# A change to a kernel

A Trainium2 kernel in raw Bass for eight cores. Each change is traced through the code before it is run; then its result is given, and at the end why.

## The inputs

From the reference program:

~~~python
D_MODEL = 1024
BATCH = 1
SEQ = 2048
DEPTH = 1
CHUNK = 64
N_META = 16
MIX_WIDTH = D_MODEL
ATTN_WIDTH = MIX_WIDTH // 2
POOL_WIDTH = MIX_WIDTH - ATTN_WIDTH
HEAD_DIM = 64
N_HEADS = ATTN_WIDTH // HEAD_DIM
POOL_WINDOWS = (2, 4, 8, 16)
N_POOL_GROUPS = len(POOL_WINDOWS)
POOL_GROUP_DIM = POOL_WIDTH // N_POOL_GROUPS
IN_WIDTH = 3 * ATTN_WIDTH + N_HEADS + POOL_WIDTH
D_FF = 128 * int(round(8 * D_MODEL / 3 / 128))
CONV_WIDTH = 3
Q_BLOCK = 128
EPS = 1e-6
NEG_BIG = -1e30
kernel_name = "hybrid_fox_pool_convffn_block"
_drawn_inputs = setup_inputs
def setup_inputs(seed: int = 0) -> dict:
    key = jax.random.key(seed)
    ks = jax.random.split(key, 16)
    f32 = jnp.float32
    n = lambda k, shape, s: (jax.random.normal(k, shape, f32) * s)
    return {
        "x": n(ks[0], (BATCH, SEQ, D_MODEL), 1.0),
        "meta_tokens": n(ks[1], (N_META, D_MODEL), 1.0),
        "norm1_g": 1.0 + n(ks[2], (DEPTH, D_MODEL), 0.02),
        "w_in": n(ks[3], (DEPTH, D_MODEL, IN_WIDTH), D_MODEL ** -0.5),
        "b_f": 3.0 + n(ks[4], (DEPTH, N_HEADS), 0.5),
        "w_pool": n(ks[5], (DEPTH, N_POOL_GROUPS, POOL_GROUP_DIM, POOL_GROUP_DIM), POOL_GROUP_DIM ** -0.5),
        "pool_scale": 1.0 + n(ks[6], (DEPTH, POOL_WIDTH), 0.1),
        "w_out": n(ks[7], (DEPTH, MIX_WIDTH, D_MODEL), MIX_WIDTH ** -0.5),
        "norm2_g": 1.0 + n(ks[8], (DEPTH, D_MODEL), 0.02),
        "w_up": n(ks[9], (DEPTH, D_MODEL, 2 * D_FF), D_MODEL ** -0.5),
        "conv_w": n(ks[10], (DEPTH, CONV_WIDTH, 2 * D_FF), CONV_WIDTH ** -0.5),
        "conv_b": n(ks[11], (DEPTH, 2 * D_FF), 0.01),
        "w_down": n(ks[12], (DEPTH, D_FF, D_MODEL), D_FF ** -0.5),
        "normf_g": 1.0 + n(ks[13], (D_MODEL,), 0.02),
    }
def setup_inputs(seed=0):
    import zlib
    import numpy as np
    out = dict(_drawn_inputs(seed))
    spreads = {}
    factors = {'meta_tokens': 2.872, 'norm1_g': 4.256, 'norm2_g': 4.548, 'conv_b': 8.0, 'normf_g': 2.741}
    for name, (base, spread) in spreads.items():
        noise = np.random.default_rng([zlib.crc32(name.encode()), seed]).standard_normal(out[name].shape)
        drawn = base * np.exp(spread * noise) if base else spread * noise
        out[name] = __import__('jax').numpy.asarray(drawn.astype(out[name].dtype))
    for name, factor in factors.items():
        out[name] = (out[name] * factor).astype(out[name].dtype)
    return out
~~~

## The kernel

This version passes the check below. Parts that the changes do not touch are left out, as marked.

~~~python
from contextlib import ExitStack
import concourse.bass as bass
from concourse import mybir
ALU = mybir.AluOpType
ACT = mybir.ActivationFunctionType
AX_X = mybir.AxisListType.X
F32 = mybir.dt.float32
F32R = mybir.dt.float32r
CORES = 8
P = 128
D = 1024
KT = D // P
SEQ = 2048
META = 16
L = META + SEQ
# ... lines 16 to 22 left out
FF = 2688
FT = FF // P
EPS = 1e-6
NEG = -1e30
SCALE = float(HD) ** -0.5
OWN = SEQ // CORES
HALO = 2
QN = OWN + HALO
REACH = 16
UN = QN + REACH
BLOCKS = (TILES - 1) // 2
KC = 416
KEY_BLOCKS = [(c, min(KC, L - c)) for c in range(0, L, KC)]
VH = AW // 2 + HEADS // 2
VD = HD + 1
PASSES = (("hi", "hi"), ("hi", "lo"), ("lo", "hi"))
SMALL = {}
# ... lines 40 to 52 left out
AT = {item: i for i, item in enumerate(STREAM)}
# ... lines 54 to 66 left out
def before(slot, i, first=0):
# ... lines 68 to 74 left out
def step_splits(j):
    first = AT["gate", 0] + AHEAD if j == 0 else AT["gate", j - 1] + AHEAD + 3
# ... lines 77 to 81 left out
def block_cols(b):
    first = block_tiles(b)[0]
    return frames(first)[0], sum(frames(t)[1] for t in block_tiles(b))
# ... lines 85 to 89 left out
MAX_ORDER = list(range(1, TILES)) + [0]
SLAG = 3
PROBS = 6
NS = TILES
MAX_HALVES = [[x for x in range(NS) if 1 + x * 21 // NS == half] for half in range(2 * NS)]
TURN_AT, SPREAD_AT = 12, 14
COPY_AT = {0: (1, 4), 1: (2, 4), 2: (4, 1), 3: (4, 4), 4: (6, 1), 5: (6, 4), 6: (7, 4)}
INV_AT = {0: (3, NS - 1), 1: (5, NS - 1), 2: (7, 1)}
# ... lines 98 to 105 stand in the diff
FIRST_TURN, FIRST_SPREAD = (2, 5), (3, 1)
# ... lines 107 to 112 stand in the diff
class Pair:
    def __init__(self, hi, lo):
        self.hi, self.lo = hi, lo
    def part(self, name):
        return self.hi if name == "hi" else self.lo
def encoder_block(nc, i_, out):
    with ExitStack() as ctx:
        def sb(name, shape, dt=F32, at=ctx):
            return at.enter_context(nc.sbuf_tensor(name, shape, dt))
        def sem(name):
            return ctx.enter_context(nc.semaphore(name))
        def pair(name, shape, at=ctx):
            return Pair(sb(name + "_hi", shape, F32R, at), sb(name + "_lo", shape, F32R, at))
# ... lines 126 to 134 stand in the diff
        halves = sb("halves", [P, P])
        run_first = [sb(f"run_first{e}", [P, QN]) for e in range(2)]
        u32 = sb("u32", [P, GROUPS, UN])
        raw = [sb(f"raw{s}", [P, KT // 2 * VH]) for s in range(EARLY_RAW)]
        def region(size, *layouts):
# ... lines 140 to 143 left out
            sb(f"region{region_count.append(0) or len(region_count)}", [P, size // 4])
            return made
        region_count = []
        first_slots, WK, (k1_odd, slots_a), slots_b = region(
            4 * L * 4,
            lambda at: [pair(f"first{s}", [P, D], at) for s in range(4)],
            lambda at: pair("WK", [P, 4 * D], at),
            lambda at: (sb("K11", [P, L], F32R, at), [pair(f"slot_a{s}", [P, D], at) for s in range(3)]),
# ... lines 152 to 166 left out
        (xo_sq, _, raw_first), V32, (h2, sq2, xg, up, cv) = region(
            TILES * HEADS * VD * 4,
            lambda at: (sb("xo_sq", [P, KT, UN], F32, at), sb("gap", [P, 5 * HEADS * VD - KT * UN], F32, at),
                        [sb(f"raw_first{s}", [P, KT // 2 * VH], F32, at) for s in range(FIRST_RAW)]),
            lambda at: sb("V32", [P, TILES, HEADS, VD], F32, at),
            lambda at: (sb("h2", [P, KT, QN], F32, at), sb("sq2", [P, 4, QN], F32, at), pair("xg", [P, KT, QN], at),
# ... lines 173 to 175 left out
        xT, xk, (prob, o_sb, sums, cat32, dd, wsum, run_second) = region(
# ... lines 177 to 179 left out
            lambda at: ([sb(f"prob{s}", [P, QN], F32, at) for s in range(PROBS)], sb("o_sb", [P, QN], F32, at),
                        sb("sums", [P, QN], F32, at),
                        sb("cat32", [P, KT, QN], F32, at), pair("dd", [P, GROUPS, QN], at),
                        [sb(f"wsum{s}", [P, UN], F32, at) for s in range(2)],
                        [sb(f"run_second{e}", [P, QN], F32, at) for e in range(2)]))
        run = [run_first, run_second]
        sqf = cat32[:, :, 0:OWN]
        (x_raw, x_sq), (Q1, Q2), (x_own, hid) = region(
            2 * KT * (META + 2 * P) * 4,
            lambda at: (sb("x_raw", [P, KT, META + 2 * P], F32, at), sb("x_sq", [P, KT, META + 2 * P], F32, at)),
            lambda at: (sb("Q1", [P, HEADS, QN], F32R, at), sb("Q2", [P, HEADS, QN], F32R, at)),
            lambda at: (sb("x_own", [P, KT, QN], F32, at), [pair(f"hid{s}", [P, OWN], at) for s in range(2)]))
        top = fe[:, 0, 0:4]
        q32, (shift_hi, diag) = region(
            PAIRS * QN * 4,
            lambda at: sb("q32", [P, PAIRS, QN], F32, at),
            lambda at: (sb("shift_hi", [P, QN], F32R, at), sb("diag", [P, QN], F32, at)))
        bank = [ctx.enter_context(nc.psum_tensor(f"bank{b}", [P, 512], F32)) for b in range(8)]
        own_ps, v_ps, stat_ps, turn_ps = bank[0:6], bank[2:6], bank[6], bank[7]
        key_ps = bank[0:2] + bank[4:6] + bank[2:4]
        score_ps, max_ps, o_ps = [bank[2], bank[0], bank[1]], [bank[4], bank[5], bank[7]], [bank[3], bank[6]]
        map_ps, out_ps, up_ps, y_ps = bank[4:6], bank[0:3], [bank[2], bank[0], bank[1]], bank[3:7]
        small_landed, own_landed = sem("small_landed"), sem("own_landed")
        xo_landed, x_landed = ([sem(f"{n}{half}") for half in range(2)] for n in ("xo_landed", "x_landed"))
        xk_landed = [sem(f"xk_landed{s}") for s in range(KEY_RAW)]
        xkhi_done, xklo_done, xk_used = sem("xkhi_done"), sem("xklo_done"), sem("xk_used")
        raw_landed = [sem(f"raw_landed{s}") for s in range(len(raw))]
        consts, consts_r, ones_set, v_ones_set = sem("consts"), sem("consts_r"), sem("ones_set"), sem("v_ones_set")
        w_hi, w_lo_pool, w_lo_dve = sem("w_hi"), sem("w_lo_pool"), sem("w_lo_dve")
        sq_done, add_done, xhi_done, xlo_done = sem("sq_done"), sem("add_done"), sem("xhi_done"), sem("xlo_done")
        token_step, token_done, stats_done, mean_done, root_done, rstd_done = (sem(n) for n in (
            "token_step", "token_done", "stats_done", "mean_done", "root_done", "rstd_done"))
        proj_done, proj_out, v_done, v_out = sem("proj_done"), sem("proj_out"), sem("v_done"), sem("v_out")
        f_step, f_act, f_ready, f_summed, gate_done = (sem(n) for n in (
            "f_step", "f_act", "f_ready", "f_summed", "gate_done"))
        q_rows, k_rows, qhi_done, qlo_done = sem("q_rows"), sem("k_rows"), sem("qhi_done"), sem("qlo_done")
        khi_done, klo_done = [sem(f"khi_done{s}") for s in range(2)], sem("klo_done")
        kdup_done = [sem(f"kdup_done{s}") for s in range(2)]
        run_done = sem("run_done")
        max_done, max_read, turn_done, top_done, diag_done = (sem(n) for n in (
            "max_done", "max_read", "turn_done", "top_done", "diag_done"))
        spread_done, shift_step, shift_done = sem("spread_done"), sem("shift_step"), sem("shift_done")
        score_done, exp_done, pv_done, o_copied = (sem(n) for n in ("score_done", "exp_done", "pv_done", "o_copied"))
        sums_set, recip_done, sums_spread, norm_done = (sem(n) for n in (
            "sums_set", "recip_done", "sums_spread", "norm_done"))
        pool_step, d_done, dhi_done, dlo_done = sem("pool_step"), sem("d_done"), sem("dhi_done"), sem("dlo_done")
        map_done, map_read, cat_hi, cat_lo = sem("map_done"), sem("map_read"), sem("cat_hi"), sem("cat_lo")
        out_done, h2_done, sq2_done, sq2_added, stat2_done = (sem(n) for n in (
            "out_done", "h2_done", "sq2_done", "sq2_added", "stat2_done"))
        xg_hi, xg_lo, mean2, root2, rstd2 = (sem(n) for n in ("xg_hi", "xg_lo", "mean2", "root2", "rstd2"))
        up_done, up_out, tap_set, tap_done = sem("up_done"), sem("up_out"), sem("tap_set"), sem("tap_done")
        conv_done = [sem(f"conv_done{w}") for w in range(2)]
# ... lines 232 to 239 stand in the diff
        PROJ_UNITS = KEY_UNIT + len(KEY_BLOCKS) * PAIRS
        ALL_V, ALL_S = len(V_UNITS), HEADS * NS
        def const(name, n=None):
            c = small[:, SMALL[name]]
            return c if n is None else c[:, n:n + 1]
        def taps(j, w):
            c0 = SMALL["conv"].start + 4 * (2 * j + w)
            return [small[:, c0 + t:c0 + t + 1] for t in range(4)]
        def lo_sem(i):
            return (w_lo_dve if lo_on_vector(i) else w_lo_pool), lo_count(i)
        def weights(i):
            kind, n = STREAM[i]
            if kind == "k":
                return WK, n * D
# ... lines 254 to 256 left out
        def normed(part):
            if part == 0:
                return xo, xo_raw, xo_sq, slice(0, UN), rstd_own[:, :]
            c0, n = block_cols(part - 1)
            r0 = META if part > 1 and part % 2 else 0
            return xT[(part - 1) % 2], x_raw, x_sq, slice(r0, r0 + n), rstd[:, c0:c0 + n]
        def tile_cols(t):
            b = 0 if t == 0 else (t - 1) // 2
            c0 = normed(b + 1)[3].start + frames(t)[0] - block_cols(b)[0]
            return xT[b % 2], slice(c0, c0 + P)
# ... lines 267 to 275 left out
                    "out": (out_done, n + 1), "gate": (up_done, 2 * n + 1), "value": (up_done, 2 * n + 2),
                    "down": (dn_done, n + 1)}[kind]
        def head_rows(h):
            return (slice(0, HD), 64, 96) if h % 2 == 0 else (slice(HD, P), 0, 32)
        def square_at(m):
            return 1 + (m - 1) % 3 if m else 0
        def other_half(h):
            return slice(HD, P) if h % 2 == 0 else slice(0, HD)
        def chunk_cols(c):
            return slice(KEY_BLOCKS[c][0], sum(KEY_BLOCKS[c]))
        def lows(h):
            return CHUNKS + h
# ... lines 288 to 290 left out
        def _(sp):
            def load_weights(i):
                kind, n = STREAM[i]
                last = before(raw_slot, i)
                if STAGED <= i < STAGED + EARLY_RAW:
                    sp.wait_ge(xklo_done, len(KEY_ITEMS))
                elif last is not None:
                    sp.wait_ge(*lo_sem(last))
                elif i >= LATE:
                    sp.wait_ge(klo_done, lows(HEADS - 1))
                s = raw_slot(i)
                sp.dma_start(raw[s][:, 0:width(i)], i_["w_" + kind][n]).then_inc(raw_landed[s], 16)
            def load_own(half):
                k0, k1 = HALVES[half]
                sp.dma_start(xo_raw[:, k0:k1, :], i_["xq"][:, k0:k1, :]).then_inc(xo_landed[half], 16)
            def load_x(b, half):
                k0, k1 = HALVES[half]
                n = block_cols(b)[1]
                if b:
                    sp.wait_ge(xlo_done, KT * b + k1)
                    sp.wait_ge(sq_done, 2 * b + half + 1)
                src = i_["x0"] if b == 0 else i_["xb"][b - 1]
                sp.dma_start(x_raw[:, k0:k1, 0:n], src[:, k0:k1, :]).then_inc(x_landed[half], 16)
            def load_key_item(x):
                if x < KEY_RAW:
                    sp.wait_ge(*lo_sem(AT["k", 2 + x // 2]))
                else:
                    sp.wait_ge(xklo_done, x - KEY_RAW + 1)
                n = KEY_BLOCKS[KEY_ITEMS[x][0]][1]
                sp.dma_start(key_raw(x), i_["xk"][x][:, 0:n]).then_inc(xk_landed[x % KEY_RAW], 16)
            def copy_keys(h):
                sp.wait_ge(khi_done[h % 2], CHUNKS * (h // 2 + 1))
                if h == 1:
                    sp.wait_ge(proj_done, PROJ_UNITS)
# ... lines 325 to 327 left out
            sp.dma_start(small[:, :], i_["small"]).then_inc(small_landed, 16)
# ... lines 329 to 352 left out
                load_weights(i)
            sp.wait_ge(score_done, ALL_S)
# ... lines 355 to 365 stand in the diff
        @block.gpsimd
        def _(pool):
# ... lines 368 to 375 left out
            for t, value in ((ident, 0.0), (mask, 0.0), (tri, 1.0)):
                nc.gpsimd.memset(t[:, :], value).then_inc(consts, 1)
            pool.wait_ge(consts, 3)
            nc.gpsimd.affine_select(out=ident[:, :], in_=ident[:, :], compare_op=ALU.not_equal, fill=1.0,
# ... lines 380 to 418 left out
            def windows(g):
                u, now, width_now, k = u32[:, g, :], u32[:, g, :], 1, 0
                while width_now < WINDOWS[g]:
                    first = 2 * width_now - 1
# ... lines 423 to 447 left out
                    after(OUT_EARLY[h][-1])
            for m in range(KT // 2 - 1):
# ... lines 450 to 460 stand in the diff
                w, w0 = weights(i)
                act.wait_ge(raw_landed[raw_slot(i)], 16 * raw_uses(i))
# ... lines 463 to 465 left out
                elif kind != "v":
                    last = before(pair_slot, i)
                    if last is not None:
                        act.wait_ge(*used(last))
                    elif i == STAGED:
                        act.wait_ge(v_done, ALL_V)
                    elif STAGED < i < STAGED + 4:
                        act.wait_ge(proj_done, PROJ_UNITS)
                    elif i >= STAGED:
# ... lines 475 to 479 left out
            def squares(part, half):
                k0, k1 = HALVES[half]
# ... lines 482 to 486 left out
                nc.scalar.activation(xq[:, k0:k1, 0:n], xr[:, k0:k1, 0:n], ACT.Square).then_inc(sq_done, 1)
            def x_hi(part, half):
                k0, k1 = HALVES[half]
# ... lines 490 to 497 left out
            def key_x_hi(x):
# ... lines 499 to 507 left out
                nc.scalar.activation(to.hi[:, 0:n], key_raw(x), ACT.Copy, scale=const("g1", k)).then_inc(xkhi_done, 1)
            def roots(part):
                act.wait_ge(mean_done, part + 1)
                factor = normed(part)[4]
                nc.scalar.activation(factor, factor, ACT.Sqrt).then_inc(root_done, 1)
            def values_out(b, units):
                act.wait_ge(token_done, b + 2)
                act.wait_ge(v_ones_set, 1)
                for v in units:
                    t, e = V_UNITS[v]
                    act.wait_ge(v_done, v + 1)
                    heads, ps, scale = slice(4 * e, 4 * e + 4), v_ps[v % 4], rstd_tok[:, t:t + 1]
# ... lines 520 to 537 left out
            def exps(h, n):
                s, c0 = NS * h + n, first_query(n)
# ... lines 540 to 542 left out
                nc.scalar.activation(prob[s % PROBS][:, c0:QN], score_ps[s % 3][:, c0:QN], ACT.Exp, scale=SCALE,
                                     bias=gate[:, n, h:h + 1]).then_inc(exp_done, 1)
# ... lines 545 to 557 left out
                else:
                    act.wait_ge(norm_done, k + 1)
                nc.scalar.activation(cat.hi[:, k, :], cat32[:, k, :], ACT.Copy).then_inc(cat_hi, 1)
# ... lines 561 to 567 stand in the diff
            split_hi(AT["q", 0])
            x_hi(0, 1)
            split_hi(AT["q", 1])
# ... lines 571 to 606 left out
            for n, (src, function, scale, bias) in enumerate(((fz, ACT.Abs, 1.0, 0.0), (fe, ACT.Exp, -1.0, 0.0),
# ... lines 608 to 612 left out
                nc.scalar.activation(fe[:, :, :], src[:, :, :], function, scale=scale, bias=bias).then_inc(f_act, 1)
            nc.scalar.activation(gate8[:, 0, 0:1], ones[:, 0:1], ACT.Exp).then_inc(f_act, 1)
# ... lines 615 to 660 left out
            def square_own(m):
                if m >= 4:
                    act.wait_ge(sq2_added, m - 3)
                nc.scalar.activation(sq2[:, square_at(m), :], h2[:, m, :], ACT.Square).then_inc(sq2_done, 1)
            for m in range(KT):
# ... lines 666 to 668 left out
                nc.scalar.activation(xg.hi[:, m, :], h2[:, m, :], ACT.Copy, scale=const("g2", m)).then_inc(xg_hi, 1)
# ... lines 670 to 677 left out
            nc.scalar.activation(rstd[:, 0:QN], rstd[:, 0:QN], ACT.Sqrt).then_inc(root2, 1)
            for i in range(done, AT["gate", 0] + AHEAD):
                split_hi(i)
            def first_tap(j, w):
                u, t = 2 * j + w, taps(j, w)
                act.wait_ge(up_out, u + 1)
                if w == 1 and j >= 2:
                    act.wait_ge(hid_lo, j - 1)
                nc.scalar.activation(cv[w][j % 2][:, :], up[w][:, 2:QN], ACT.Identity, scale=t[2], bias=t[3]) \
                    .then_inc(tap_set, 1)
            for j in range(FT):
                ahead = step_splits(j)
                for i in ahead[:1]:
                    split_hi(i)
                s = j % 2
# ... lines 693 to 724 stand in the diff
                w, w0 = weights(i)
                part = slice(w0, w0 + width(i))
                dve.wait_ge(w_hi, i + 1)
                nc.vector.tensor_tensor(w.lo[:, part], raw[raw_slot(i)][:, 0:width(i)], w.hi[:, part].bitcast(F32),
                                        ALU.subtract).then_inc(w_lo_dve, 1)
            def x_lo(part, half):
                to, xr, _, cols, _ = normed(part)
                n = cols.stop - cols.start
                for k in range(*HALVES[half]):
                    dve.wait_ge(xhi_done, KT * part + k + 1)
                    nc.vector.scalar_tensor_tensor(to.lo[:, k, cols], xr[:, k, 0:n], const("g1", k),
                                                   to.hi[:, k, cols].bitcast(F32), ALU.mult, ALU.subtract) \
                        .then_inc(xlo_done, 1)
            def key_x_lo(x):
# ... lines 739 to 741 left out
                nc.vector.scalar_tensor_tensor(to.lo[:, 0:n], key_raw(x), const("g1", k), to.hi[:, 0:n].bitcast(F32),
                                               ALU.mult, ALU.subtract).then_inc(xklo_done, 1)
            def add_squares(part):
# ... lines 745 to 747 left out
                for step, half in enumerate((4, 2)):
                    if step:
                        dve.wait_ge(add_done, 2 * part + 1)
                    nc.vector.tensor_tensor(xq[:, 0:half, 0:n], xq[:, 0:half, 0:n], xq[:, half:2 * half, 0:n],
                                            ALU.add).then_inc(add_done, 1)
            def factors(part):
# ... lines 754 to 756 left out
                nc.vector.tensor_scalar(factor, stat_ps[:, 0:n], 1.0 / D, EPS, ALU.mult, ALU.add).then_inc(mean_done, 1)
                dve.wait_ge(root_done, part + 1)
                nc.vector.reciprocal(factor, factor).then_inc(rstd_done, 1)
            def token_factors(b):
                dve.wait_ge(rstd_done, b + 2)
                tiles = block_tiles(b)
                for step, group in enumerate(([tiles[0:1]] if b == 0 else []) + [tiles[-2:]]):
                    n, c0, done = len(group), frames(group[0])[0], b + step + (b > 0)
                    kept = token_diag[:, 0:n * P].rearrange("p (t c) -> p t c", t=n)
                    dve.wait_ge(token_done, done)
                    nc.vector.tensor_tensor(kept, rstd[:, c0:c0 + n * P].rearrange("p (t c) -> p t c", t=n),
                                            ident[:, :].rearrange("p (t c) -> p t c", t=1).to_broadcast([P, n, P]),
                                            ALU.mult).then_inc(token_step, 1)
# ... lines 770 to 772 left out
            def queries_out(m):
                dve.wait_ge(rstd_done, 1)
                dve.wait_ge(proj_done, Q_UNIT + m + 1)
                nc.vector.tensor_tensor(q32[:, m, :], own_ps[(Q_UNIT + m) % 6][:, 0:QN], rstd_own[:, REACH:UN],
                                        ALU.mult).then_inc(proj_out, 1)
# ... lines 778 to 781 left out
            def keys_out(b, m):
# ... lines 783 to 785 left out
                nc.vector.tensor_tensor(K32[:, m, c0:c0 + n], key_ps[w % 6][:, 0:n], rstd[:, c0:c0 + n],
                                        ALU.mult).then_inc(proj_out, 1)
            def maxima(h, x):
                n, r = MAX_ORDER[x], run[h % 2][x % 2]
                c0, key_gate = first_query(n), gate8[:, n, h:h + 1]
                dve.wait_ge(max_done, NS * h + x + 1)
                ps = max_ps[(NS * h + x) % 3]
                if x < 2:
                    if h >= 2 and x == 0:
                        dve.wait_ge(turn_done, h - 1)
                    nc.vector.tensor_scalar(r[:, :], ps[:, 0:QN], key_gate, None, ALU.add).then_inc(max_read, 1)
# ... lines 797 to 804 left out
            def tops(h):
# ... lines 806 to 809 left out
                nc.vector.tensor_tensor(diag[:, 0:2 * P].rearrange("p (t c) -> p t c", t=2),
                                        ident[:, :].rearrange("p (t c) -> p t c", t=1).to_broadcast([P, 2, P]),
                                        top[:, 0:2].rearrange("p (t c) -> p t c", c=1).to_broadcast([P, 2, P]),
                                        ALU.mult).then_inc(diag_done, 1)
                nc.vector.tensor_scalar(diag[:, 2 * P:QN], ident[:, P - HALO:P], top[:, 2:3], None, ALU.mult) \
                    .then_inc(diag_done, 1)
            def shifts(h):
                _, hi, lo = head_rows(h)
                dve.wait_ge(spread_done, h + 1)
                nc.vector.tensor_copy(shift_hi[lo:lo + 1, :], turn_ps[lo:lo + 1, 0:QN]).then_inc(shift_step, 1)
                nc.vector.tensor_copy(Q2[hi:hi + 1, h, :], turn_ps[hi:hi + 1, 0:QN]).then_inc(shift_done, 1)
                dve.wait_ge(shift_step, h + 1)
                nc.vector.tensor_tensor(Q2[lo:lo + 1, h, :], turn_ps[lo:lo + 1, 0:QN],
                                        shift_hi[lo:lo + 1, :].bitcast(F32), ALU.subtract).then_inc(shift_done, 1)
            def reciprocals(p, x, n=1):
                dve.wait_ge(o_copied, 4 * (p + 1))
                part = slice(x * QN // RECIPS, (x + n) * QN // RECIPS)
                nc.vector.reciprocal(sums[64:P, part], sums[64:P, part]).then_inc(recip_done, n)
            def normalise(p):
                dve.wait_ge(sums_spread, p + 1)
                nc.vector.tensor_tensor(cat32[:, p, :], o_sb[:, :], turn_ps[:, 0:QN], ALU.mult).then_inc(norm_done, 1)
            def map_out(g):
                dve.wait_ge(map_done, g + 1)
                nc.vector.tensor_scalar(cat32[:, PAIRS + g, :], map_ps[g % 2][:, 0:QN], const("p_scale", g), None,
                                        ALU.mult).then_inc(map_read, 1)
            def cat_lows(x):
                k = CAT_ORDER[x]
                dve.wait_ge(cat_hi, x + 1)
# ... lines 838 to 846 stand in the diff
            x_lo(0, 0)
            split_lo(AT["q", 0])
# ... lines 849 to 854 left out
            factors(0)
# ... lines 856 to 890 left out
            nc.vector.tensor_tensor(fz[:, :, :], fz[:, :, :], b_f, ALU.add).then_inc(f_step, 1)
# ... lines 892 to 899 left out
            nc.vector.tensor_tensor(fz[:, :, :], fz[:, :, :], by_tile("valid"), ALU.mult).then_inc(f_ready, 1)
# ... lines 901 to 913 left out
                nc.vector.tensor_tensor(gate[:, :, :], gate[:, :, :], by_tile("bias"), ALU.add).then_inc(gate_done, 1)
# ... lines 915 to 996 left out
            nc.vector.tensor_scalar(rstd[:, 0:QN], turn_ps[:, 0:QN], 1.0 / D, EPS, ALU.mult, ALU.add).then_inc(mean2, 1)
            dve.wait_ge(root2, 1)
            nc.vector.reciprocal(rstd[:, 0:QN], rstd[:, 0:QN]).then_inc(rstd2, 1)
            dve.wait_ge(rstd2, 1)
            def scale_up(j, w):
                u = 2 * j + w
                dve.wait_ge(up_done, u + 1)
# ... lines 1004 to 1021 stand in the diff
                dve.wait_ge(hid_hi, j + 1)
                nc.vector.tensor_tensor(hid[j % 2].lo[:, :], cv[1][j % 2][:, :], hid[j % 2].hi[:, :].bitcast(F32),
# ... lines 1024 to 1028 left out
            for j in range(FT):
# ... lines 1030 to 1034 left out
                if j == FT - 1:
# ... lines 1036 to 1038 left out
                if 1 <= j < FT - 1:
# ... lines 1040 to 1045 left out
                dve.wait_ge(conv_done[1], j + 1)
                nc.vector.tensor_tensor(cv[1][j % 2][:, :], cv[0][j % 2][:, :], cv[1][j % 2][:, :], ALU.mult) \
                    .then_inc(prod_done, 1)
# ... lines 1049 to 1067 stand in the diff
        def _(pe):
            def split_products(dst, w, w0, moving, ks, first=True, last=True):
                for x, k in enumerate(ks):
                    for y, (a, b) in enumerate(PASSES):
                        mm = nc.tensor.matmul(dst, w.part(a)[:, w0 + k * P:w0 + (k + 1) * P], moving(b, k),
                                              start=first and x == 0 and y == 0,
                                              stop=last and x == len(ks) - 1 and y == 2)
                return mm
            def project(u, i, c0):
# ... lines 1077 to 1080 left out
                for k in range(KT):
                    if u == 0:
                        pe.wait_ge(xlo_done, k + 1)
                    mm = split_products(own_ps[u % 6][:, 0:UN - c0], w, w0, lambda b, k: xo.part(b)[:, k, c0:UN], [k],
                                        k == 0, k == KT - 1)
                mm.then_inc(proj_done, 1)
            def stats(part):
# ... lines 1088 to 1092 left out
                for k in range(2):
                    mm = nc.tensor.matmul(stat_ps[:, 0:n], ones[:, :], xq[:, k, 0:n], start=k == 0, stop=k == 1)
                mm.then_inc(stats_done, 1)
            def values(b):
                pe.wait_ge(xlo_done, KT * (b + 2))
                for v in range(units_before(b), units_before(b + 1)):
# ... lines 1099 to 1107 left out
                    for k in range(KT):
                        for y, (a, c) in enumerate(PASSES):
                            w0 = (e * KT + k) * VH
                            mm = nc.tensor.matmul(v_ps[v % 4][:, 0:VH], x.part(a)[:, k, cols], WV.part(c)[:, w0:w0 + VH],
                                                  start=k == 0 and y == 0, stop=k == KT - 1 and y == 2)
                    mm.then_inc(v_done, 1)
# ... lines 1114 to 1126 left out
            def keys(b):
                for k in range(KT):
                    pe.wait_ge(xklo_done, KT * b + k + 1)
                    for m in range(PAIRS):
                        mm = key_products(b, m, k)
# ... lines 1132 to 1135 left out
            def last_keys(b):
                for m in range(PAIRS):
                    for k in range(KT):
                        if m == 0:
                            pe.wait_ge(xklo_done, KT * b + k + 1)
                        mm = key_products(b, m, k)
# ... lines 1142 to 1149 left out
            def mask_future(ps, n):
                c0 = frames(n)[0] - (L - QN)
                first = max(0, -c0)
# ... lines 1153 to 1155 left out
            def maxima(h, x):
                n, c0 = MAX_ORDER[x], first_query(MAX_ORDER[x])
                m, k0 = NS * h + x, frames(n)[0]
# ... lines 1159 to 1169 left out
                mm = nc.tensor.matmul(ps[:, c0:QN], K2[h % 2][:, k0:k0 + P], Q2[:, h, c0:QN], start=True, stop=True)
                (mask_future(ps, n) or mm).then_inc(max_done, 1)
            def turn(h):
# ... lines 1173 to 1179 left out
                for x, c0 in enumerate((0, P, QN - P)):
                    mm = nc.tensor.transpose(turn_ps[:, x * P:(x + 1) * P], run[h % 2][0][:, c0:c0 + P], ident[:, :])
# ... lines 1182 to 1191 left out
            def scores(h, n):
                s, c0, k0 = NS * h + n, first_query(n), frames(n)[0]
# ... lines 1194 to 1204 left out
                mm = nc.tensor.matmul(ps[:, c0:QN], K1[h % 2][:, k0:k0 + P], Q1[:, h, c0:QN], start=False, stop=True)
                (mask_future(ps, n) or mm).then_inc(score_done, 1)
            def weigh(h, n):
                s, c0 = NS * h + n, first_query(n)
# ... lines 1209 to 1211 left out
                nc.tensor.matmul(o_ps[h % 2][0:VD, c0:QN], V32[:, n, h, :], prob[s % PROBS][:, c0:QN], start=n == 0,
                                 stop=True, skip_group_check=True).then_inc(pv_done, 1)
# ... lines 1214 to 1222 left out
            def mix(m, order, first, last):
# ... lines 1224 to 1230 left out
                mm = split_products(out_ps[m % 3][:, 0:QN], w, 0, lambda b, k: cat.part(b)[:, k, :],
                                    [CAT_ORDER[x] for x in order], first, last)
                if last:
                    mm.then_inc(out_done, 1)
            def square_sums():
                pe.wait_ge(sq2_added, KT - 1)
                pe.wait_ge(norm_done, PAIRS)
# ... lines 1238 to 1244 stand in the diff
                    stats(0)
            for g in range(GROUPS):
                project(U_UNIT + g, AT["u", g], 0)
# ... lines 1248 to 1296 left out
            def up_tile(j, w, ks=range(KT)):
# ... lines 1298 to 1304 left out
                for k in ks:
                    if u == 0:
                        pe.wait_ge(xg_lo, k + 1)
                    mm = split_products(up_ps[u % 3][:, 0:QN], pair_w, 0, lambda b, k: xg.part(b)[:, k, :], [k],
                                        k == 0, k == KT - 1)
                if KT - 1 in ks:
                    mm.then_inc(up_done, 1)
            def down_tile(j):
                i = AT["down", j]
                pe.wait_ge(*lo_sem(i))
                pe.wait_ge(hid_lo, j + 1)
                w, _ = weights(i)
                for m in range(KT):
                    part = y_ps[m // 2][:, m % 2 * OWN:(m % 2 + 1) * OWN]
                    for y, (a, b) in enumerate(PASSES):
                        mm = nc.tensor.matmul(part, w.part(a)[:, m * P:(m + 1) * P], hid[j % 2].part(b)[:, :],
                                              start=j == 0 and y == 0 and m % 2 == 0, stop=j == FT - 1 and y == 2,
                                              skip_group_check=True)
                    if j == FT - 1:
                        mm.then_inc(y_done, 1)
                if j < FT - 1:
                    mm.then_inc(dn_done, 1)
            up_tile(0, 0, range(KT - 1))
# ... lines 1328 to 1330 left out
            up_tile(0, 1, range(KT // 2, KT))
            for kind, j in MLP[2:]:
                if kind == "down":
# ... lines 1334 to 1347 stand in the diff
    w_in, o_f, o_p = a["w_in"][0], 3 * AW, 3 * AW + HEADS
    def tiled(w):
        return w.reshape(-1, P, w.shape[1]).transpose(1, 0, 2)
# ... lines 1351 to 1355 left out
    shared = {
# ... lines 1357 to 1362 left out
        "w_down": a["w_down"][0].reshape(FT, P, D),
# ... lines 1364 to 1374 left out
    for c in range(CORES):
# ... lines 1376 to 1382 left out
        first = L - QN - off
# ... lines 1384 to 1387 left out
        for item, (b, k) in enumerate(KEY_ITEMS):
            c0, n = KEY_BLOCKS[b]
# ... lines 1390 to 1413 left out
~~~

## The check

Each version is built for the chip and then run in the instruction-level simulator with its race detector on. The run must end, and the outputs must be finite and agree with the reference within bounds. A version can fail by a data race, a semaphore race, a deadlock, NaN or inf, wrong values, a read of memory that it has not written, or a refusal by the build. The simulator fills memory that was never written with NaN and refuses most reads of bytes that still belong to an earlier tile. The race detector takes semaphore waits and drains, with what follows from them, as order. Queue order serves between TensorE's matmuls and transposes, except in the row-tile case below; on another engine it does not order a compute instruction's write after an earlier compute instruction's read, whatever the distance. It also counts as data races, when nothing orders them, two engines on one PSUM bank and 32-partition quadrant, reads included; two matmuls from different row tiles of one tiling mode into one bank and quadrant; and two Pool instructions in which different Q7 cores both read or both write the same 16 partitions, the cores being counted from each operand's start partition. A wait on an engine's compute instruction covers its earlier compute instructions. Most reads of SBUF or PSUM bytes last written under another tensor's name are refused, padding included.

## Change 1, to the kernel above

~~~diff
--- before.py
+++ after.py
@@ -98,8 +98,8 @@
 RECIP_AT = [6, 8, 10, 13, 15, 16]
 RECIPS = len(RECIP_AT)
 CAT_ORDER = [0, 1, 2, 4, 5, 6, 7, 3]
-GAIN_ORDER = [0, 3, 1, 2]
-STORE_ORDER = [0, 1, 3, 2]
+Y_PARTS = [(0, 2), (2, 4), (4, 6), (6, 7), (7, 8)]
+Y_ORDER = [0, 2, 3, 1]
 AHEAD = 6
 FIRST_MAX = {(0, k): [k - 2] for k in range(2, 8)} | {(1, k): [6 + k] for k in range(4)}
 FIRST_MAX |= {(1, 4): [10, 11], (1, 5): [12], (1, 6): [13], (1, 7): [14], (2, 0): [15], (2, 1): [16]}
@@ -107,6 +107,7 @@
 HALVES = [(0, KT // 2), (KT // 2, KT)]
 KEY_ITEMS = [(b, k) for b in range(len(KEY_BLOCKS)) for k in range(KT)]
 KEY_SLOTS, KEY_RAW = 10, 4
+ACT_TAPS = FT - 2
 EARLY_ITEMS = 5
 def first_query(n):
     return max(0, frames(n)[0] - (L - QN))
@@ -126,9 +127,11 @@
         small = sb("small", [P, SMALL_N])
         ident, mask = sb("ident", [P, P]), sb("mask", [P, P])
         ident_r, mask_r = sb("ident_r", [P, P], F32R), sb("mask_r", [P, P], F32R)
+        eps = sb("eps", [P, 1])
         ones, minus, tri = sb("ones", [P, P]), sb("minus", [P, P]), sb("tri", [P, P])
         rstd, rstd_own = sb("rstd", [P, L]), sb("rstd_own", [P, UN])
         token_diag = sb("token_diag", [P, 2 * P])
+        root_tok = sb("root_tok", [P, 2])
         rstd_tok = sb("rstd_tok", [P, TILES])
         fz, fe, ftot = (sb(n, [P, TILES, HEADS]) for n in ("fz", "fe", "ftot"))
         gate, gate8 = sb("gate", [P, TILES, HEADS]), sb("gate8", [P, TILES, HEADS])
@@ -232,8 +235,8 @@
         silu_done, prod_done, hid_hi, hid_lo = (sem(n) for n in ("silu_done", "prod_done", "hid_hi", "hid_lo"))
         dn_done, y_done, y_added, sqf_done, sqf_added, statf_done = (sem(n) for n in (
             "dn_done", "y_done", "y_added", "sqf_done", "sqf_added", "statf_done"))
-        meanf, rootf, rstdf, y_gained, y_normed, y_normed_last = (sem(n) for n in (
-            "meanf", "rootf", "rstdf", "y_gained", "y_normed", "y_normed_last"))
+        rootf, rstdf, diagf_done, spreadf_done, y_gained, y_gained_late, y_normed = (sem(n) for n in (
+            "rootf", "rstdf", "diagf_done", "spreadf_done", "y_gained", "y_gained_late", "y_normed"))
         y_stored = [sem(f"y_stored{m}") for m in range(KT // 2)]
         block = ctx.enter_context(nc.Block())
         Q_UNIT, U_UNIT, KEY_UNIT = 0, PAIRS, PAIRS + GROUPS
@@ -355,11 +358,8 @@
             sp.dma_start(x_own[:, :, :], i_["x_own"]).then_inc(own_landed, 16)
             for i in range(LATE + LATE_RAW, len(STREAM)):
                 load_weights(i)
-            for m in STORE_ORDER:
-                if m == KT // 2 - 1:
-                    sp.wait_ge(y_normed_last, 1)
-                else:
-                    sp.wait_ge(y_normed, m + 1)
+            for n, m in enumerate(Y_ORDER):
+                sp.wait_ge(y_normed, n + 1)
                 sp.dma_start(out[:, 2 * m:2 * m + 2, :], h2[:, 2 * m:2 * m + 2, HALO:QN]).then_inc(y_stored[m], 16)
             for m in range(KT // 2):
                 sp.wait_ge(y_stored[m], 16)
@@ -450,11 +450,6 @@
                 pool.wait_ge(sqf_done, m + 1)
                 nc.gpsimd.tensor_tensor(sqf[:, 2 * m, :], sqf[:, 2 * m, :], sqf[:, 2 * m + 1, :], ALU.add) \
                     .then_inc(sqf_added, 1)
-            pool.wait_ge(rstdf, 1)
-            pool.wait_ge(y_gained, 2 * (GAIN_ORDER.index(KT // 2 - 1) + 1))
-            y = h2[:, KT - 2:KT, HALO:QN]
-            factors = rstd[:, 0:OWN].rearrange("p (e c) -> p e c", e=1).to_broadcast([P, 2, OWN])
-            nc.gpsimd.tensor_tensor(y, y, factors, ALU.mult).then_inc(y_normed_last, 1)
         @block.scalar
         def _(act):
             def split_hi(i):
@@ -561,7 +556,7 @@
             act.wait_ge(consts, 6)
             for src, dst in ((ident, ident_r), (mask, mask_r)):
                 nc.scalar.activation(dst[:, :], src[:, :], ACT.Copy).then_inc(consts_r, 1)
-            act.wait_ge(ones_set, 5)
+            act.wait_ge(ones_set, 6)
             nc.scalar.activation(fe[:, 0, 0:1], ones[:, 0:1], ACT.Sqrt)
             act.wait_ge(small_landed, 16)
             x_hi(0, 0)
@@ -693,32 +688,33 @@
                 if j == FT - 1:
                     for w in range(2):
                         first_tap(j, w)
+                elif j == ACT_TAPS:
+                    first_tap(j, 0)
                 act.wait_ge(conv_done[0], j + 1)
                 nc.scalar.activation(cv[0][s][:, :], cv[0][s][:, :], ACT.Silu).then_inc(silu_done, 1)
-                if j == FT - 1:
-                    act.wait_ge(rstd2, 1)
-                    nc.scalar.activation(gate8[:, 0, 0:1], ones[:, 0:1], ACT.Sqrt)
+                if j == ACT_TAPS:
+                    first_tap(j, 1)
                 for i in ahead[1:]:
                     split_hi(i)
                 act.wait_ge(prod_done, j + 1)
                 if j >= 2:
                     act.wait_ge(dn_done, j - 1)
                 nc.scalar.activation(hid[s].hi[:, :], cv[1][s][:, :], ACT.Copy).then_inc(hid_hi, 1)
+            act.wait_ge(rstd2, 1)
+            nc.scalar.activation(gate8[:, 0, 0:1], ones[:, 0:1], ACT.Sqrt)
             def gains(m):
                 act.wait_ge(sqf_done, m + 1)
                 for k in (2 * m, 2 * m + 1):
                     y = h2[:, k, HALO:QN]
                     nc.scalar.activation(y, y, ACT.Copy, scale=const("gf", k)).then_inc(y_gained, 1)
-            for m in range(KT // 2):
-                act.wait_ge(y_added, m + 1)
-                nc.scalar.activation(sqf[:, 2 * m:2 * m + 2, :], h2[:, 2 * m:2 * m + 2, HALO:QN], ACT.Square) \
-                    .then_inc(sqf_done, 1)
-            for m in GAIN_ORDER[:2]:
-                gains(m)
-            act.wait_ge(meanf, 1)
-            nc.scalar.activation(rstd[:, 0:OWN], rstd[:, 0:OWN], ACT.Sqrt).then_inc(rootf, 1)
-            for m in GAIN_ORDER[2:]:
-                gains(m)
+            for n, (k0, k1) in enumerate(Y_PARTS):
+                act.wait_ge(y_added, n + 1)
+                nc.scalar.activation(sqf[:, k0:k1, :], h2[:, k0:k1, HALO:QN], ACT.Square).then_inc(sqf_done, 1)
+            gains(0)
+            act.wait_ge(statf_done, 1)
+            nc.scalar.activation(root_tok[:, :], turn_ps[:, 0:2], ACT.Sqrt, scale=1.0 / D, bias=eps[:, :]) \
+                .then_inc(rootf, 1)
+            gains(1)
         @block.vector
         def _(dve):
             def split_lo(i):
@@ -838,9 +834,10 @@
                 nc.vector.tensor_tensor(cat.lo[:, k, :], cat32[:, k, :], cat.hi[:, k, :].bitcast(F32),
                                         ALU.subtract).then_inc(cat_lo, 1)
             nc.vector.memset(ones[:, :], 1.0).then_inc(ones_set, 1)
+            nc.vector.memset(eps[:, :], EPS).then_inc(ones_set, 1)
             nc.vector.memset(minus[:, :], -1.0).then_inc(ones_set, 1)
             nc.vector.memset(halves[:, :], 0.0).then_inc(ones_set, 1)
-            dve.wait_ge(ones_set, 3)
+            dve.wait_ge(ones_set, 4)
             for e in range(2):
                 nc.vector.memset(halves[64 + 32 * e:65 + 32 * e, e * HD:(e + 1) * HD], 1.0).then_inc(ones_set, 1)
             dve.wait_ge(small_landed, 16)
@@ -1004,18 +1001,18 @@
                 nc.vector.tensor_tensor(up[w][:, :], up_ps[u % 3][:, 0:QN], rstd[:, 0:QN], ALU.mult).then_inc(up_out, 1)
             def convolve(j, w):
                 u, to, t = 2 * j + w, cv[w][j % 2], taps(j, w)
-                if j == FT - 1:
-                    dve.wait_ge(tap_set, w + 1)
+                if j >= ACT_TAPS:
+                    dve.wait_ge(tap_set, u - 2 * ACT_TAPS + 1)
                 else:
                     dve.wait_ge(up_out, u + 1)
                     if w == 1 and j >= 2:
                         dve.wait_ge(hid_lo, j - 1)
                     nc.vector.tensor_scalar(to[:, :], up[w][:, 2:QN], t[2], t[3], ALU.mult, ALU.add) \
                         .then_inc(tap_done, 1)
-                taps_before = 2 * u - (w if j == FT - 1 else -1)
+                taps_before = 2 * u if j < ACT_TAPS else u + 2 * ACT_TAPS - 1
                 for tap in (1, 0):
-                    if tap == 0 or j < FT - 1:
-                        dve.wait_ge(tap_done, taps_before + 1 - tap)
+                    if tap == 0 or j < ACT_TAPS:
+                        dve.wait_ge(tap_done, taps_before + 2 - tap)
                     nc.vector.scalar_tensor_tensor(to[:, :], up[w][:, tap:OWN + tap], t[tap], to[:, :], ALU.mult,
                                                    ALU.add).then_inc(tap_done if tap else conv_done[w], 1)
             def hidden_lo(j):
@@ -1049,19 +1046,30 @@
                 for i in ahead[2:]:
                     split_lo(i)
             hidden_lo(FT - 1)
-            for m in range(KT // 2):
-                dve.wait_ge(y_done, 2 * m + 2)
-                y = h2[:, 2 * m:2 * m + 2, HALO:QN]
-                nc.vector.tensor_tensor(y, y_ps[m][:, :].rearrange("p (e c) -> p e c", e=2), y, ALU.add) \
+            for n, (k0, k1) in enumerate(Y_PARTS):
+                dve.wait_ge(y_done, k1)
+                y = h2[:, k0:k1, HALO:QN]
+                part = y_ps[k0 // 2][:, k0 % 2 * OWN:(k0 % 2 + k1 - k0) * OWN]
+                nc.vector.tensor_tensor(y, part.rearrange("p (e c) -> p e c", e=k1 - k0), y, ALU.add) \
                     .then_inc(y_added, 1)
-            dve.wait_ge(statf_done, 1)
-            nc.vector.tensor_scalar(rstd[:, 0:OWN], turn_ps[:, 0:OWN], 1.0 / D, EPS, ALU.mult, ALU.add).then_inc(meanf, 1)
+            for k in range(4, KT):
+                dve.wait_ge(sqf_done, 3 + max(0, k - 5))
+                y = h2[:, k, HALO:QN]
+                nc.vector.tensor_scalar(y, y, const("gf", k), None, ALU.mult).then_inc(y_gained_late, 1)
             dve.wait_ge(rootf, 1)
-            nc.vector.reciprocal(rstd[:, 0:OWN], rstd[:, 0:OWN]).then_inc(rstdf, 1)
+            nc.vector.reciprocal(root_tok[:, :], root_tok[:, :]).then_inc(rstdf, 1)
             dve.wait_ge(rstdf, 1)
-            factors_f = rstd[:, 0:OWN].rearrange("p (e c) -> p e c", e=1).to_broadcast([P, 2, OWN])
-            for m in range(KT // 2 - 1):
-                dve.wait_ge(y_gained, 2 * (GAIN_ORDER.index(m) + 1))
+            nc.vector.tensor_tensor(token_diag[:, :].rearrange("p (t c) -> p t c", t=2),
+                                    ident[:, :].rearrange("p (t c) -> p t c", t=1).to_broadcast([P, 2, P]),
+                                    root_tok[:, :].rearrange("p (t c) -> p t c", c=1).to_broadcast([P, 2, P]),
+                                    ALU.mult).then_inc(diagf_done, 1)
+            dve.wait_ge(spreadf_done, 1)
+            factors_f = map_ps[0][:, 0:OWN].rearrange("p (e c) -> p e c", e=1).to_broadcast([P, 2, OWN])
+            for m in Y_ORDER:
+                if m < 2:
+                    dve.wait_ge(y_gained, 2 * m + 2)
+                else:
+                    dve.wait_ge(y_gained_late, 2 * m - 2)
                 y = h2[:, 2 * m:2 * m + 2, HALO:QN]
                 nc.vector.tensor_tensor(y, y, factors_f, ALU.mult).then_inc(y_normed, 1)
         @block.tensor
@@ -1238,7 +1246,7 @@
                 nc.tensor.matmul(turn_ps[:, 0:QN], ones[:, :], sq2[:, 0, :], start=True, stop=True) \
                     .then_inc(stat2_done, 1)
             pe.wait_ge(consts, 6)
-            pe.wait_ge(ones_set, 5)
+            pe.wait_ge(ones_set, 6)
             for m in range(PAIRS):
                 project(Q_UNIT + m, AT["q", m], REACH)
                 if m == 2:
@@ -1334,14 +1342,23 @@
                     down_tile(j)
                 else:
                     up_tile(j, ("gate", "value").index(kind))
+            def token_squares(m, first=False, last=False):
+                for e in range(2):
+                    mm = nc.tensor.matmul(turn_ps[:, e:e + 1], sqf[:, m, e * P:(e + 1) * P], ones[:, 0:1],
+                                          start=first and e == 0, stop=last, skip_group_check=True)
+                return mm
             pe.wait_ge(rstd2, 1)
             for m in range(0, KT - 2, 2):
                 pe.wait_ge(sqf_added, m // 2 + 1)
-                nc.tensor.matmul(turn_ps[:, 0:OWN], ones[:, :], sqf[:, m, :], start=m == 0, stop=False)
-            pe.wait_ge(sqf_done, KT // 2)
+                token_squares(m, first=m == 0)
             for m in (KT - 2, KT - 1):
-                mm = nc.tensor.matmul(turn_ps[:, 0:OWN], ones[:, :], sqf[:, m, :], start=False, stop=m == KT - 1)
+                pe.wait_ge(sqf_done, m - 2)
+                mm = token_squares(m, last=m == KT - 1)
             mm.then_inc(statf_done, 1)
+            pe.wait_ge(diagf_done, 1)
+            pe.wait_ge(y_added, len(Y_PARTS))
+            nc.tensor.matmul(map_ps[0][:, 0:OWN], ones[:, :], token_diag[:, :], start=True, stop=True) \
+                .then_inc(spreadf_done, 1)
 def host(inputs):
     import numpy as np
     a = {k: np.asarray(v) for k, v in inputs.items()}
~~~

### Trace

1. The diff, in order:
- Constants: `GAIN_ORDER` and `STORE_ORDER` go; `Y_PARTS` (five parts) and `Y_ORDER = [0, 2, 3, 1]` come. `ACT_TAPS = FT - 2` = 19.
- Buffers: `eps` [P, 1] and `root_tok` [P, 2] are new.
- Semaphores: `meanf` and `y_normed_last` go; `diagf_done`, `spreadf_done`, `y_gained_late` come.
- SP: the stores wait on `y_normed` only, in `Y_ORDER`.
- Pool: the last normalisation block is removed.
- Scalar: `ones_set` wait 5 becomes 6; the first taps of tile 19 move here; the Sqrt preload moves after the loop; squares run per part; the root is taken from `turn_ps[:, 0:2]`.
- Vector: memset of `eps`; tap counts; y adds per part; late gains; `token_diag` is built; the factors come from `map_ps[0]`.
- TensorE: `ones_set` 6; `token_squares` into two columns of bank 7; a spread matmul into `map_ps[0]`.

2. `ones_set`. The vector queue increments for `ones`, `eps`, `minus`, `halves`: 4. The wait `dve.wait_ge(ones_set, 4)` covers the `halves` memset before its two pieces are set, giving 6. The scalar and tensor waits of 6 cover every one, `eps` included. All increments come from one engine, so the count is unambiguous in the printed lines. `eps` is written before its only printed read, the root's bias, a [P, 1] operand.

3. Tap counts. FT = 2688/128 = 21, so tiles 19 and 20 take their first tap on the scalar engine.
- At u = 0, the first tap makes `tap_done` 1; tap 1 waits 0+2-1 = 1 and makes 2; tap 0 waits 2.
- At u = 37 (the last with j < 19), the count ends at 76.
- At u = 38, `taps_before` = 38+38-1 = 75; tap 1 skips that wait because `tap_set` 1 has been awaited; it makes 77, and tap 0 waits 77.
- At u = 41, tap 1 makes 80 and tap 0 waits 78+2 = 80; `tap_set` is awaited at 4, matching four `first_tap` calls. The counts close.

4. Can the scalar queue deadlock at j = 19? `first_tap(19, 0)` needs `up_out` 39; then `conv_done[0]` 20, which needs `tap_set` 1, already issued. `first_tap(19, 1)` follows the Silu and needs `up_out` 40 and `hid_lo` 18. Some lines of the vector loop are left out, but its printed convolution asks nothing of the scalar engine beyond those taps. As to `cv[0][1]`, its earlier reader is the product of tile 17, and the scalar engine awaited `prod_done` 18 in iteration 17. No cycle appears in the printed lines.

5. The y adds. The old loop waited `2 * m + 2`, so both halves of a bank were done. The new one has `dve.wait_ge(y_done, k1)` and `part = y_ps[k0 // 2][:, k0 % 2 * OWN:...]`, with OWN = 256. `y_ps` is `bank[3:7]`.
- n = 0: (0, 2), wait 2, bank 3, columns 0:512.
- n = 2: (4, 6), wait 6, bank 5, columns 0:512.
- n = 3: (6, 7), wait 7, bank 6, columns 0:256.
- n = 4: (7, 8), wait 8, bank 6, columns 256:512.

6. Is anything on TensorE still writing bank 6 when part 3 reads it? In `down_tile(20)`, the loop over m writes `y_ps[m // 2][:, m % 2 * OWN:(m % 2 + 1) * OWN]` and does `mm.then_inc(y_done, 1)` after each m. `y_done` = 7 says m = 6 is complete. Next come three matmuls for m = 7 into `y_ps[3][:, 256:512]`, again bank 6, on all 128 partitions. They have no wait on `y_added` in front of them: the three waits of `down_tile` stand before the loop over m. Nor does the vector read wait for them, since 7 is reached without m = 7. So a vector read and TensorE writes share one bank and all four quadrants with no order either way.

7. Do the disjoint columns save it? No. The Trainium skill's PSUM page states that two engines on one bank and quadrant collide even at disjoint columns, TensorE write against VectorE read included, and the check counts exactly that as a data race. The three earlier vector adds may delay part 3, but a delay is not an order.

8. Statistics. `token_squares(0, first=True)` starts at e = 0, clearing bank 7's bits; e = 1 finds its column's bit clear and overwrites; later m add. The previous read of `turn_ps` is covered by `rstd2`. The last two wait `sqf_done` 4 and 5, the single-column-tile squares, which are parts 3 and 4. `rootf` follows `statf_done`, the last matmul.

9. The spread writes `map_ps[0]`, bank 4, which is also `y_ps[1]`. `y_added` 5 covers every vector read of it. The vector reads afterwards wait `spreadf_done`, and the multiplication takes one PSUM input only, which is legal. `token_diag` is written after `rootf`, late in the vector queue; its remaining early readers lie in left-out lines.

10. Late gains. k = 4, 5, 6, 7 wait `sqf_done` 3, 3, 4, 5, so each square has read h2 before the in-place write. The norms wait `y_gained` 2 (m = 0) and 4 (m = 1), and `y_gained_late` 2 (m = 2) and 4 (m = 3). The stores wait `y_normed` 1 to 4 in the same `Y_ORDER`. These close.

11. Weighing: counts, factor path and stores hold in the printed lines. The split of the last pair into (6, 7) and (7, 8) leaves the vector read of bank 6 unordered against the m = 7 matmuls in that same bank on every schedule. The forecast is a data race report at the add of part 3.

Verdict before the run: it fails with a data race (chance of passing: 4 in 100).

### Result

The version failed with a data race.

~~~text
PsumBankConflict: PSUM bank conflict (core 0): DVE READ(bank6) and the earlier PE WRITE(bank6) both use PSUM bank 6, partitions 0-31, and nothing orders them: the earlier instruction is PE instruction #3853 and engine DVE is only synchronized with PE instructions through #3850.
Prior Instruction I-8507 :  PE Matmult out=[dt.float32@bank6_set+256:[[512, 128], [1, 256]]] in=[dt.float32r@hid0_hi_set:[[256, 128], [1, 256]], dt.float32r@slot_b_lo_set+896:[[1024, 128], [1, 128]]] start_tensor_calc=False stop_tensor_calc=True tile_size=(128, 128) tile_position=(0, 0)  update:S[y_done]++1
Current Instruction I-3631 : DVE TensorTensor wait:S[y_done]>=7 out=[dt.float32@h2_set+1550:[[2064, 128], [1, 256]]] in=[dt.float32@bank6_set:[[512, 128], [1, 256]], dt.float32@h2_set+1550:[[2064, 128], [1, 256]]] op=AluOpType.add  update:S[y_added]++1
~~~

## Trying a fix

Step 6 found it: DVE waits for `y_done` 7, PE #3850, while #3853 is the last m = 7 pass into bank 6, columns 256:512. The part (6, 7) needs count 8; rounding the wait up to the bank's last tile supplies it and keeps `Y_PARTS`.

~~~diff
--- before.py
+++ after.py
@@ -1048,5 +1048,5 @@
             hidden_lo(FT - 1)
             for n, (k0, k1) in enumerate(Y_PARTS):
-                dve.wait_ge(y_done, k1)
+                dve.wait_ge(y_done, k1 + k1 % 2)
                 y = h2[:, k0:k1, HALO:QN]
                 part = y_ps[k0 // 2][:, k0 % 2 * OWN:(k0 % 2 + k1 - k0) * OWN]
~~~

The waits become 2, 4, 6, 8, 8, so every add follows both column tiles of its bank, and TensorE posts exactly 8 without waiting for an add. No cycle or space is added. The remaining risk is a second fault behind the first: the token columns, the spread into bank 4, or the early use of `token_diag`. The counts of the first two close in the printed lines, which outweighs that risk. Chance of passing: 90 in 100.

The patched version passed the check.

The pass confirms the wait on the whole bank and bears out the counts that the forecast trusted; the patched version was not run on a chip. The patch cures the fault. It gives up the overlap of the m = 6 add with the m = 7 matmuls, while the five parts and their separate squares stay. The other four waits (2, 4, 6 and 8) were even already, so the printed adds show no further place to mend.

## Why change 1 failed

The rule that decides the case is the check's, and the Trainium skill's PSUM page gives it too: two engines on one bank and quadrant need an order between them, whatever columns they use. Before change 1 the last pair waited `2 * m + 2` = 8, which covered both halves of its bank.

A run on a chip could go wrong too: the PSUM page says a colliding read mostly returns wrong data and raises `PSUM_COLLISION`. Whether the two meet in time there was not tested.

The trace in hindsight. The forecast before the run was right. Step 6 decided it, and step 7 closed the escape through disjoint columns.

One detail in step 6 is false: "the three waits of `down_tile`" are two in the code, `pe.wait_ge(*lo_sem(i))` and `pe.wait_ge(hid_lo, j + 1)`. The finding does not depend on it.

Step 4's freedom from a cycle and step 9's early readers of `token_diag` rested in part on left-out lines. The failing run did not settle step 9's early readers of `token_diag`; the patched version, which keeps those lines as change 1 left them, passed with both.

To carry over. When a change splits a wait over a PSUM bank so that one half is read sooner, check whether another engine still uses the other half of that bank in the same quadrants. A count for the first half does not order the second, even at disjoint columns.
